# Two transformer layers with differential, latent and cross attention plus squared-ReLU MLPs

A Trainium2 kernel in Tile, and a series of changes to it. Each change is traced through the code, then its result is given.

The kernel carries 256 tokens in two tiles through two layers: differential attention, cross attention and an MLP, then latent attention, cross attention and an MLP. Weights and activations are split into a high part, cast on ScalarE, and a low part, subtracted on VectorE, and TensorE multiplies them in three passes into PSUM banks. Some matrix products use a scheme of seven block products in place of eight. Python generators, run as `Task`, each yield an estimated wait, so that evacuations, rotations, softmax steps and transposes are written between the matmuls. Tile orders the accesses and gives slots by tag: `raw`, `whi`, `wlo`, `unit`, `ev`, `a` and `bank`.

## The inputs

The reference program's inputs, by name, type and shape:

~~~text
x: float32 [1, 256, 2048]
mem: float32 [1, 256, 2048]
positions: int32 [1, 256]
attn_norm: float32 [2, 2048]
cross_norm: float32 [2, 2048]
mlp_norm: float32 [2, 2048]
mem_norm: float32 [2048]
final_norm: float32 [2048]
da_wqkv: float32 [1, 2048, 6144]
da_lambda: float32 [1, 4, 128]
da_subln: float32 [1, 256]
da_wo: float32 [1, 2048, 2048]
mla_wdown: float32 [1, 2048, 1088]
mla_q_norm: float32 [1, 512]
mla_kv_norm: float32 [1, 512]
mla_wuq: float32 [1, 512, 3072]
mla_wukv: float32 [1, 512, 4096]
mla_wo: float32 [1, 2048, 2048]
ca_wq: float32 [2, 2048, 512]
ca_wkv: float32 [2, 2048, 1024]
ca_wo: float32 [2, 512, 2048]
mlp_wup: float32 [2, 2048, 8192]
mlp_wdown: float32 [2, 8192, 2048]
~~~

## The kernel

This version passes the check below. Parts that the changes do not touch are left out, as marked.

~~~python
import math
from contextlib import ExitStack
import numpy as np
import concourse.bass as bass
import concourse.tile as tile
from concourse import mybir
from concourse._compat import with_exitstack
F32 = mybir.dt.float32
F32R = mybir.dt.float32r
I32 = mybir.dt.int32
AF = mybir.ActivationFunctionType
ALU = mybir.AluOpType
AX = mybir.AxisListType
P = 128
D = 2048
S = 256
NT = 2
CH = 512
EPS = 1e-6
WARM = 13
RAWS = 7
MLP_BLOCKS = 8
SEVEN = (1, 2, 3, 4, 5, 6, 7)
EVS = 7
T_EV, T_TURN, T_ROT, T_SM, T_SQ, T_ADD, T_NORM, T_LAT = 2.6, 2.6, 12.0, 6.5, 4.4, 2.2, 6.5, 6.0
NEG = -1.0e30
LAMBDA_INIT = 0.8 - 0.6 * math.exp(-0.3 * 0)
SC_DA = 1.0 / math.sqrt(128)
SC_MLA = 1.0 / math.sqrt(192)
SC_CA = 1.0 / math.sqrt(128)
DA_ROT, MLA_ROPE = 32, 64
NF = DA_ROT // 2 + MLA_ROPE // 2
G_ATTN, G_CROSS, G_MLP, G_MEM, G_Q, G_KV, G_SUB, NG = 0, 32, 64, 96, 112, 116, 120, 122
C_ID, C_MASK, C_FREQ, NC_ = 0, 128, 256, 256 + NF
@with_exitstack
def trunk(ctx, tc, x, xT, mem, memT, positions, gcols, gfinal, lam_vecs, consts, W, out):
    nc = tc.nc
    def pool(name, bufs, space=None):
        kw = {"space": space} if space else {}
        return ctx.enter_context(tc.tile_pool(name=name, bufs=bufs, **kw))
    keep = pool("keep", 1)
    wraw = pool("wraw", RAWS)
    whalf = pool("whalf", 4)
    units = pool("units", 12)
    work = pool("work", 2)
    small = pool("small", 3)
    banks = pool("banks", 8, bass.MemoryType.PSUM)
    serial = [0]
    def nm(s):
        serial[0] += 1
        return f"{s}_{serial[0]}"
    def unit():
        return units.tile([P, 2, 4, S], F32R, tag="unit", name=nm("unit"))
    def bank(tag="ax"):
        return banks.tile([P, CH], F32, tag="bank", name=nm(tag))
# ... lines 56 to 59 left out
        def __init__(self, gen):
            self.gen = gen
            self.done = False
            self.waits = None
            self.ready = clock[0]
            self.serial = serial[0]
            side.append(self)
            self.step()
# ... lines 68 to 98 left out
    class Held:
        def __init__(self, tile):
            self.tile = tile
            self.tasks = []
        def run(self, gen):
            self.tasks.append(Task(gen))
            return self
        def get(self, half, kk, t):
            return self.tile[:, half, kk, t * P : (t + 1) * P]
        def __getitem__(self, i):
            return self.tile[i]
    def side_bank():
        while not free_banks[0]:
            yield 0.5
        free_banks[0] -= 1
        return bank()
    def give_back():
        free_banks[0] += 1
    def mmul(o, stationary, moving, start, stop, alone=True):
        n = 1
        for d in moving.shape[1:]:
# ... lines 120 to 122 left out
    def flip(o, src):
        clock[0] += 0.109
        nc.tensor.transpose(o, src, ident)
    def f32(ap):
        return ap.bitcast(F32)
    def load(dst, src, queue=None):
        tc.keep_in_program_order((queue or nc.sync).dma_start(dst, src))
    def in_turn(ins):
        tc.stamp_issue_order_token(ins.ins, "weights")
        return ins
    def raw_tile():
        return wraw.tile([P, 4 * CH], F32, tag="raw", name=nm("raw"))
    def split_weights(src, width, pieces=2, loads=1, queue=None):
        raw = raw_tile()
        n = 4 * width
        m = n // loads
        for i in range(loads):
            load(raw[:, i * m : (i + 1) * m], src[:, i * m : (i + 1) * m], queue)
        return halves_of(raw, n, pieces)
    class split_pieces:
        def __init__(self, raw, n, pieces):
            self.raw, self.n, self.m, self.i = raw, n, n // pieces, 0
            self.halves = []
        def next(self):
            m, i = self.m, self.i
            at = i * m % (self.n // 2)
            if at == 0:
                self.halves.append([whalf.tile([P, 2 * CH], F32R, tag=tag, name=nm(tag)) for tag in ("whi", "wlo")])
            hi, lo = (w[:, at : at + m] for w in self.halves[-1])
            r = self.raw[:, i * m : (i + 1) * m]
            nc.scalar.copy(hi, r)
            in_turn(nc.vector.tensor_tensor(lo, r, f32(hi), ALU.subtract))
            self.i += 1
    def halves_of(raw, n=4 * CH, pieces=2):
        split = split_pieces(raw, n, pieces)
        for _ in range(pieces):
            split.next()
        return split.halves
    plan = []
    ready = []
    begun = []
    AHEAD = 4
    def fill():
        while len(ready) < AHEAD and plan:
            job = plan.pop(0)
            if callable(job) and job not in begun:
                job.begin()
            if plan and callable(plan[0]):
                begun.append(plan[0])
                plan[0].begin()
            if callable(job):
                ready.append(job())
# ... lines 175 to 188 left out
    def unit_part(o, a, h, hi, lo, t, first, last):
# ... lines 190 to 198 left out
        pump()
    def matmul_chunk(acts, width=CH, turns=False):
        ps = [bank("mm") for _ in range(NT)]
        n = len(acts)
        def part(u, h, hi, lo, t):
            unit_part(ps[t][:, :width], acts[u], h, hi, lo, t, u == 0, u == n - 1)
        def ready_unit(u):
            need(acts[u].tasks)
        for u in range(n - 2 if turns else n):
            for h, (hi, lo) in enumerate(take()):
                ready_unit(u)
                for t in range(NT):
                    part(u, h, hi, lo, t)
        if turns:
            parts = [(u, h, *w) for u in (n - 2, n - 1) for h, w in enumerate(take())]
            for u in (n - 2, n - 1):
                ready_unit(u)
            for t in range(NT):
                for p in parts:
                    part(*p, t)
        return ps
    def chunk_T(acts, dst):
        ps = [bank("mm") for _ in range(2)]
        n = len(acts)
        for u in range(n):
            for h, (hi, lo) in enumerate(take()):
                need(acts[u].tasks)
                for i in range(4):
                    o = ps[i // 2][:, i % 2 * S : (i % 2 + 1) * S]
                    for k in range(2):
                        kk = 2 * h + k
                        at = slice(k * CH + i * P, k * CH + (i + 1) * P)
                        ah, al = acts[u][:, 0, kk, :], acts[u][:, 1, kk, :]
                        first = u == 0 and kk == 0 and i % 2 == 0
                        last = u == n - 1 and kk == 3 and i % 2 == 1
                        mmul(o, hi[:, at], ah, first, False, False)
                        mmul(o, hi[:, at], al, False, False, False)
                        mmul(o, lo[:, at], ah, False, last, False)
                pump()
        def task():
            for p in range(2):
                pair_T(dst, p, ps[p])
            yield T_TURN
        dst.run(task())
    def pair_T(dst, p, ps):
        hi = dst[:, 0, 2 * p : 2 * p + 2, :]
        src = ps.rearrange("p (h q) -> p h q", h=2)
        nc.scalar.copy(hi, src)
        nc.vector.tensor_tensor(dst[:, 1, 2 * p : 2 * p + 2, :], src, f32(hi), ALU.subtract)
    def mm3(o, sh, sl, mh, ml, start, stop):
        mmul(o, sh, mh, start, False)
        mmul(o, sh, ml, False, False)
        mmul(o, sl, mh, False, stop)
    const = work.tile([P, NC_], F32, tag="ev", name="const", padded_shape=[P, CH], bufs=EVS)
    g = keep.tile([P, NG], F32, name="g")
    pos = keep.tile([P, NT], I32, name="pos")
    lamv = work.tile([P, 4, P], F32, tag="ev", name="lamv", bufs=EVS)
    xs = [keep.tile([P, D], F32, name=f"x{t}") for t in range(NT)]
    identr = keep.tile([P, P], F32R, name="identr")
    ident = f32(identr)
    maskr = keep.tile([P, P], F32R, name="maskr")
    mhalf = keep.tile([P, 1], F32, name="mhalf")
    nc.vector.memset(mhalf, -0.5)
    def split(dst, t, src):
        n = src.shape[1]
        hi = dst[:, 0, :n, t * P : (t + 1) * P]
        nc.scalar.copy(hi, src)
        nc.vector.tensor_tensor(dst[:, 1, :n, t * P : (t + 1) * P], src, f32(hi), ALU.subtract)
    def scaled(src, cols):
        tmp = work.tile([P, 4, P], F32, tag="ev", name=nm("xg"), bufs=EVS)
        nc.vector.tensor_tensor(tmp, src, cols.unsqueeze(2).broadcast_to([P, 4, P]), ALU.mult)
        return tmp
    def transpose4(src, pt):
        for k in range(4):
            flip(pt[:, k * P : (k + 1) * P], src[:, k * P : (k + 1) * P])
        return pt.rearrange("p (k t) -> p k t", k=4)
    def given_unit(src, u, gcol, pieces=None):
        dst = Held(unit())
        rows = raw_tile().rearrange("p (k t) -> p k t", t=S)
        for k, n in ((0, 1), (1, 1), (2, 2)) if pieces else ((0, 2), (2, 2)):
            load(rows[:, k : k + n], src[:, 4 * u + k : 4 * u + k + n, :])
            if pieces and k == 0:
                load(g, gcols)
            for i in range(k, k + n):
                if pieces:
                    pieces.next()
                raw, hi, gain = rows[:, i], dst[:, 0, i], g[:, gcol + 4 * u + i : gcol + 4 * u + i + 1]
                nc.scalar.activation(hi, raw, AF.Copy, scale=gain)
                nc.vector.scalar_tensor_tensor(dst[:, 1, i], raw, gain, f32(hi), ALU.mult, ALU.subtract)
        return dst
    def sum_squares(acc, src):
        junk = work.tile([P, CH], mybir.dt.bfloat16, tag="junk", name=nm("junk"), bufs=1)
        nc.scalar.activation(junk[:, : src.shape[1]], src, AF.Square, accum_out=acc)
    def rsqrt_mean(ss, n, count, extra=None):
        r = small.tile([P, 4], F32, tag="rs", name=nm("rs"))
        nc.vector.tensor_scalar(r[:, :n], ss, 1.0 / count, EPS, ALU.mult, ALU.add)
        nc.gpsimd.tensor_tensor(r[:, :n], r[:, :n], mhalf.broadcast_to([P, n]), ALU.pow)
        return r
    def row_norm(ss, count):
        tot = small.tile([P, 1], F32, tag="tot", name=nm("tot"))
        nc.vector.tensor_reduce(tot, ss, AX.X, ALU.add)
        return rsqrt_mean(tot, 1, count)
    def times(r, c, keep_name):
        o = small.tile([P, 1], F32, tag="times", name=nm(keep_name))
        nc.vector.tensor_scalar(o, r, c, None, ALU.mult)
        return o
    class Stream:
        def __init__(self, gcol):
            self.gcol = gcol
            self.units = {}
            self.ss = [small.tile([P, 4], F32, tag="ss", name=nm("ss"), bufs=6) for _ in range(NT)]
# ... lines 310 to 313 left out
            def task():
                sum_squares(self.ss[t][:, c : c + 1], xc)
                yield T_ADD
                pt = transpose4(xc, ps)
                split(self.units[c], t, scaled(pt, g[:, self.gcol + 4 * c : self.gcol + 4 * c + 4]))
                yield T_TURN
            self.units[c].run(task())
        def done(self):
            self.rstd = [row_norm(self.ss[t], D)[:, 0:1] for t in range(NT)]
            return [self.units[c] for c in range(4)]
    class Forms(Stream):
        def __init__(self, gcol):
            super().__init__(gcol)
            self.raw = [raw_tile().rearrange("p (k t) -> p k t", t=P) for _ in range(NT)]
            self.forms = {}
        def form(self, key):
            if key not in self.forms:
                self.forms[key] = Held(unit().rearrange("p a k (h t) -> p a (k h) t", t=P))
            return self.forms[key]
        def pieces(self, key):
            f = self.form(key)
            return f.tasks, lambda half, kk: f[:, half, kk]
# ... lines 336 to 342 left out
            def task():
                sum_squares(self.ss[t][:, c : c + 1], xc)
                yield T_ADD
                pt = transpose4(xc, ps)
                rows = self.raw[t][:, 4 * c : 4 * c + 4]
                cols = g[:, self.gcol + 4 * c : self.gcol + 4 * c + 4]
                nc.vector.tensor_tensor(rows, pt, cols.unsqueeze(2).broadcast_to([P, 4, P]), ALU.mult)
                self.halves((t, c // 2), c % 2, rows)
                yield T_TURN
# ... lines 352 to 369 left out
        def done(self):
            self.rstd = [row_norm(self.ss[t], D)[:, 0:1] for t in range(NT)]
            keys = ("s1", "s2", "s3", "s4")
            task = Task(self.sums())
            for key in keys:
                self.form(key).tasks.append(task)
            return self
        def unit_of(self, u):
            return FormUnit(self, u)
    class GivenForms(Forms):
        def __init__(self, units):
            self.units = units
            self.forms = {}
            task = Task(self.sums())
            for key in ("s1", "s2", "s3", "s4"):
                self.form(key).tasks.append(task)
        def sums(self):
            for x in range(2):
                rows = f32(unit()).rearrange("p a k t -> p (a k) t")
                for h in range(2):
                    part = self.units[2 * h + x].tile
                    in_turn(nc.vector.tensor_tensor(rows[:, 4 * h : 4 * h + 4], f32(part[:, 0]), f32(part[:, 1]), ALU.add))
                    yield T_TURN
                views = [rows[:, 4 * h : 4 * h + 4, t * P : (t + 1) * P] for t in range(NT) for h in range(2)]
                for _ in self.sums_of(x, *views):
                    yield T_TURN
        def pieces(self, key):
            if key in self.forms:
                return super().pieces(key)
            t, h = key
            return [], lambda half, kk: self.units[2 * h + kk // 4].get(half, kk % 4, t)
    class FormUnit:
        def __init__(self, forms, u):
            self.tiles = [forms.form((t, u // 2)) for t in range(NT)]
            self.at = 4 * (u % 2)
            self.tasks = [k for f in self.tiles for k in f.tasks]
        def get(self, half, kk, t):
            return self.tiles[t][:, half, self.at + kk]
    def add_residual(t, c, ps):
        xc = xs[t][:, c * CH : (c + 1) * CH]
        nc.vector.tensor_tensor(xc, xc, ps, ALU.add)
    def evacuate(ps, scale):
        e = work.tile([P, CH], F32, tag="ev", name=nm("ev"), bufs=EVS)
        nc.scalar.activation(e[:, : ps.shape[1]], ps, AF.Copy, scale=scale)
        return e
    def rope(view, cos, sin, heads, half):
        a, b = view[:, :, 0:half], view[:, :, half : 2 * half]
        c = cos.unsqueeze(1).broadcast_to([P, heads, half])
        s = sin.unsqueeze(1).broadcast_to([P, heads, half])
        m = [work.tile([P, heads, half], F32, tag=f"rope{i}", name=nm("rope"), padded_shape=[P, 4, 32], bufs=1) for i in range(2)]
        n = [work.tile([P, heads, half], F32, tag=f"rope{i + 2}", name=nm("rope"), padded_shape=[P, 4, 32], bufs=1) for i in range(2)]
        e = nc.gpsimd
        e.tensor_tensor(m[0], a, c, ALU.mult)
        e.tensor_tensor(m[1], b, s, ALU.mult)
        e.tensor_tensor(n[0], b, c, ALU.mult)
        e.tensor_tensor(n[1], a, s, ALU.mult)
        e.tensor_tensor(a, m[0], m[1], ALU.subtract)
        e.tensor_tensor(b, n[0], n[1], ALU.add)
    def heads_T(ps, t, scale, dst, rot=None, spare=False, given=None, given_wait=0.0):
        def task():
            while given and not given():
                yield 0.5
            e = evacuate(ps, scale() if given else scale)
            if rot:
                cos, sin, heads, half = rot
                rope(e.rearrange("p (h d) -> p h d", h=heads), cos, sin, heads, half)
            yield T_ROT + given_wait if rot else T_EV
            b = ps
            if spare:
                b = yield from side_bank()
            split(dst, t, transpose4(e, b))
            if spare:
                give_back()
            yield T_TURN
        dst.run(task())
    def values(ps, t, scale, dst):
        hi = dst[:, 0, 2 * t : 2 * t + 2, :].rearrange("p a b -> p (a b)")
        lo = dst[:, 1, 2 * t : 2 * t + 2, :].rearrange("p a b -> p (a b)")
        if scale is None:
            nc.scalar.copy(hi, ps)
            nc.vector.tensor_tensor(lo, ps, f32(hi), ALU.subtract)
            return
        nc.scalar.activation(hi, ps, AF.Copy, scale=scale)
        nc.vector.scalar_tensor_tensor(lo, ps, scale, f32(hi), ALU.mult, ALU.subtract)
    def val(v, half, kb, lo, n):
        return v[:, half, 2 * kb : 2 * kb + 2, :].rearrange("p a b -> p (a b)")[:, lo : lo + n]
    def softmax(sb, n, scale=None):
        w = CH // n
        nmax = small.tile([P, 4], F32, tag="nmax", name=nm("nmax"))
        ssum = small.tile([P, 4], F32, tag="ssum", name=nm("ssum"))
        pr = work.tile([P, CH], F32, tag="ev", name=nm("p"), bufs=EVS)
        nc.vector.tensor_reduce(nmax[:, :n], sb.rearrange("p (n k) -> p n k", n=n), AX.X, ALU.max, negate=True)
        if scale is not None:
            nc.vector.tensor_scalar(nmax[:, :n], nmax[:, :n], scale, None, ALU.mult)
        for i in range(n):
            nc.scalar.activation(
                pr[:, i * w : (i + 1) * w], sb[:, i * w : (i + 1) * w], AF.Exp,
                bias=nmax[:, i : i + 1], scale=1.0 if scale is None else scale, accum_out=ssum[:, i : i + 1],
            )
        rs = small.tile([P, 4], F32, tag="rsum", name=nm("rsum"))
        nc.vector.reciprocal(rs[:, :n], ssum[:, :n])
        return pr, rs
    def prob_T(src, n, pt):
        for i in range(n):
            flip(pt[:, i * P : (i + 1) * P], src[:, i * P : (i + 1) * P])
        o = raw_tile().bitcast(F32R)[:, : 2 * CH].rearrange("p (a c) -> p a c", a=2)
        nc.scalar.copy(o[:, 0, : n * P], pt[:, : n * P])
        nc.vector.tensor_tensor(o[:, 1, : n * P], pt[:, : n * P], f32(o[:, 0, : n * P]), ALU.subtract)
        return o
    def scores(sb, blocks, nk, t, causal):
        m = len(blocks)
        view = sb[:, : m * nk].rearrange("p (m k) -> p m k", m=m)
        masked = causal and nk == P
        if masked:
            mmul(view, identr, maskr.unsqueeze(1).broadcast_to([P, m, P]), True, False)
        for b, pairs in enumerate(blocks):
            n = len(pairs)
            for i, (q, qi, mh, ml) in enumerate(pairs):
                qs = slice(t * P, (t + 1) * P)
                end = b == m - 1 if masked else not causal
                mm3(view[:, b], q[:, 0, qi, qs], q[:, 1, qi, qs], mh, ml, i == 0 and not masked, i == n - 1 and end)
            if causal and not masked:
                mmul(view[:, b, t * P :], identr, maskr, False, True)
    def attend4(score_pairs, inputs, v, dst, causal, row_scale=None):
        pTs = [raw_tile().bitcast(F32R).rearrange("p (a b c d) -> p a b c d", a=2, b=2, c=2) for _ in range(2)]
        def probs(t, heads, nk):
            sb = yield from side_bank()
            scores(sb, [score_pairs(h, nk) for h in heads], nk, t, False)
            if causal:
                view = sb[:, : len(heads) * nk].rearrange("p (m k) -> p m k", m=len(heads))[:, :, t * P :]
                nc.vector.tensor_tensor(view, view, f32(maskr).unsqueeze(1).broadcast_to([P, len(heads), P]), ALU.add)
            pr, rs = softmax(sb, len(heads), row_scale and row_scale[t])
            nc.vector.tensor_tensor(
                pr.rearrange("p (h k) -> p h k", k=nk), pr.rearrange("p (h k) -> p h k", k=nk),
                rs[:, : len(heads)].unsqueeze(2).broadcast_to([P, len(heads), nk]), ALU.mult,
            )
            yield T_SM
            pt = transpose4(pr, sb)
            nb = nk // P
            for p in range(heads[0] // 2, heads[-1] // 2 + 1):
                at = (2 * p - heads[0]) * nb
                src = pt[:, at : at + 2 * nb].rearrange("p (h b) q -> p h b q", b=nb)
                hi = pTs[p][:, 0, :, :nb, t * P : (t + 1) * P]
                nc.scalar.copy(hi, src)
                nc.vector.tensor_tensor(pTs[p][:, 1, :, :nb, t * P : (t + 1) * P], src, f32(hi), ALU.subtract)
            give_back()
            yield T_TURN
        def weighted(po, p, i, kb, passes, first, last):
            vt = v() if callable(v) else v
            q = slice(kb * P if causal else 0, S)
            o = po[:, i * S : (i + 1) * S][:, q]
            for j, (sv, sp) in enumerate(passes):
                mmul(
                    o, val(vt, sv, kb, (2 * p + i) * P, P), pTs[p][:, sp, i, kb, q],
                    first and j == 0, last and j == len(passes) - 1,
                )
        def result(p, po):
            pair_T(dst, p, po)
        PASSES = ((0, 0), (0, 1), (1, 0))
        def task():
            for i in inputs:
                yield i
            blocks = []
            if causal:
                blocks.append(Task(probs(0, range(4), P)))
                yield 2.7
            for p in range(2):
                for t in range(1 if causal else 0, NT):
                    blocks.append(Task(probs(t, range(2 * p, 2 * p + 2), S)))
                    yield 1.3
            for b in blocks:
                yield b
            if causal:
                for p in range(2):
                    po = yield from side_bank()
                    for i in range(2):
                        for kb in range(2):
                            weighted(po, p, i, kb, PASSES, kb == 0, kb == 1)
                    result(p, po)
                    give_back()
                    yield 1.3
            else:
                pos_ = []
                for p in range(2):
                    pos_.append((yield from side_bank()))
                while not v():
                    yield 0.5
                for kb, passes in ((0, PASSES), (1, PASSES[:2]), (1, PASSES[2:])):
                    for p in range(2):
                        for i in range(2):
                            weighted(pos_[p], p, i, kb, passes, kb == 0 and i == 0, passes == PASSES[2:] and i == 1)
                for p in range(2):
                    result(p, pos_[p])
                    give_back()
            yield T_TURN
        dst.run(task())
    def attend_diff(q, k, v, dst, coef, subcols, slack):
        def block(t, heads, out):
# ... lines 568 to 574 left out
            a = work.tile([P, S], F32, tag="a", name=nm("a"))
# ... lines 576 to 598 left out
        def normed(t, blocks, out):
# ... lines 600 to 602 left out
            ss = small.tile([P, 2], F32, tag="ss2", name=nm("ss2"))
# ... lines 604 to 606 left out
            os = work.tile([P, CH], F32, tag="ev", name=nm("os"), bufs=EVS)
# ... lines 608 to 617 left out
        def task():
            for i in q.tasks + k.tasks:
                yield i
            yield slack
            out = [[], []]
            b0 = Task(block(0, (0, 1), out[0]))
            yield 4.0
            b1 = Task(block(1, (0,), out[1]))
            n0 = Task(normed(0, [b0], out[0]))
            yield 4.0
            b2 = Task(block(1, (1,), out[1]))
            yield Task(normed(1, [b1, b2], out[1]))
            yield n0
        dst.run(task())
    def plan_k(name, n, width=CH, start=0):
        plan.extend((name, start + i, width) for i in range(n))
    def plan_rows(name, g):
        plan.extend((name, 4 * c + g, CH) for c in range(4))
    def plan_cross(l):
        plan_k(f"ca_wq{l}", 4)
        plan_k(f"ca_wkv{l}", 4, start=4)
        plan_k(f"ca_wo{l}", 4)
    def plan_mlp(l):
        plan.extend(j for line in mlp_lines[l] for item in line for j in item.jobs)
    class Chunk:
        def __init__(self, l, kind, halves, c=0):
            self.kind, self.halves, self.c = kind, halves, c
            if kind == "up":
                ((b, h),) = halves
                self.all = [(f"mlp_wup{l}", 4 * (2 * b + h) + u, CH) for u in range(4)]
            else:
                self.all = [(f"mlp_wdown{l}", 8 * b + 2 * c + h, CH) for b, h in halves]
        def items(self):
            return [Item(self, u, [job]) for u, job in enumerate(self.all)]
    class Item:
        def __init__(self, of, u, jobs):
            self.of, self.u, self.jobs = of, u, jobs
    class Seven:
        ORDER = "p1", "p5", "p3", "p7", "p2", "p6", "p4"
        A = {"p1": (0, 0), "p2": (0, 1), "p3": "s4", "p4": (1, 1), "p5": "s1", "p6": "s2", "p7": "s3"}
        B = {"p1": (0, 0), "p2": (1, 0), "p3": (1, 1)}
        ADDED = {"p7": ("p6", (0, 0)), "p6": ("p4", (1, 0))}
        def __init__(self, name, chunk, b=None):
            self.name, self.chunk, self.b = name, chunk, b
            self.raw = {}
            self.banks = {}
        def source(self, i, j, x):
            return W[self.name][4 * (self.chunk + j) + 2 * i + x]
        def fetch(self, i, j, x):
            raw = raw_tile()
            load(raw, self.source(i, j, x))
            return raw
# ... lines 670 to 680 left out
        def added(self, o, block, x):
            tc.keep_in_program_order(nc.gpsimd.dma_start(o, self.source(*block, x), accum_op=ALU.add))
# ... lines 683 to 696 left out
        def items(self):
            return [Item(self, (p, x), [self.job(p, x)]) for p in self.ORDER for x in range(2)]
        def products(self, a, u, copied, out):
# ... lines 700 to 714 left out
            if x == 0:
                return
            def add(o, p, q, op=ALU.add):
                nc.vector.tensor_tensor(o, p, q, op)
            def row(tag):
                return work.tile([P, CH], F32, tag="ev", name=nm(tag), bufs=EVS)
# ... lines 721 to 748 left out
        def spent(self, p, x):
            if p == "p5":
                self.added(self.raw["p7", x], (1, 1), x)
            super().spent(p, x)
    def mlp_line(l):
        def up(b, h):
            return Chunk(l, "up", [(b, h)]).items()
        def both(b):
            return [(b, 1), (b, 0)] if b else [(b, 0), (b, 1)]
# ... lines 758 to 776 left out
        for b in SEVEN:
# ... lines 778 to 784 left out
            held = by["p4"]
        extra = len(rest) - len(pairs) - 5
        for n, (p, (x0, x1)) in enumerate(pairs):
            line.append(x0)
            if p == "p3" and extra > 0 and n > 6:
                line.append(rest.pop(0))
                extra -= 1
# ... lines 792 to 794 left out
    mlp_lines = {l: mlp_line(l) for l in range(2)}
    def diff_line(gi):
        values_of = lambda g: [("da_wqkv", 12 * g + 8 + u, CH) for u in range(4)]
        others = values_of(0) if gi == 0 else [("da_wo", 4 * c + gi - 1, CH) for c in range(4)]
        others = [Item(None, None, [job]) for job in others + values_of(gi + 1)]
        seven = Chained("da_wqkv", 3 * (gi + 1)).items()
        line, others = (others[:1], others[1:]) if gi else (others[:2], others[2:])
        for n in (1, 1, 1, 0, 1, 2, 1) if gi else (1, 1, 0, 0, 1, 2, 1):
            line += seven[:2] + others[:n]
            del seven[:2], others[:n]
        return line
    diff_lines = [diff_line(gi) for gi in range(3)]
    plan_k("da_wqkv", 8)
    for line in diff_lines:
        plan.extend(j for item in line for j in item.jobs)
    plan_rows("da_wo", 2)
    plan_k("ca_wkv0", 4)
    plan_rows("da_wo", 3)
    plan_cross(0)
    plan_mlp(0)
    plan_k("mla_wdown", 8, 3 * P)
    plan_k("mla_wdown_end", 4, 320)
    def plan_q(gi):
        plan.append(("mla_uq_rope", gi, 256))
        plan.append(("mla_uq", gi, CH))
    plan_q(0)
    for gi in range(4):
        if gi > 1:
            plan_rows("mla_wo", gi - 2)
        if gi == 0:
            plan_q(1)
        plan_k("mla_ukv", 2, start=2 * gi)
        if 0 < gi < 3:
            plan_q(gi + 1)
    plan_rows("mla_wo", 2)
    plan_k("ca_wkv1", 4)
    plan_rows("mla_wo", 3)
    plan_cross(1)
    plan_mlp(1)
    first = raw_tile()
    for i in range(4):
        load(first[:, i * CH : (i + 1) * CH], W["da_wqkv"][0][:, i * CH : (i + 1) * CH], nc.scalar)
    plan.pop(0)
    warm = keep.tile([P, 1], F32, name="warm")
    nc.scalar.activation(warm, mhalf, AF.Exp)
    blank = work.tile([P, CH], mybir.dt.bfloat16, tag="junk", name="blank", bufs=1)
    nc.vector.memset(blank, 0.0)
    idle = bank()
    for _ in range(WARM):
        nc.tensor.matmul(idle, blank[:, :P], blank, start=True, stop=True)
    acts = []
    norm = Stream(G_ATTN)
    pieces = split_pieces(first, 4 * CH, 4)
    ready.append(pieces.halves)
    for u in range(4):
        acts.append(given_unit(xT, u, G_ATTN, pieces if u == 0 else None))
        if 0 < u < 3:
            ready.append(split_weights(W["da_wqkv"][u], CH, loads=2))
            plan.pop(0)
    posf = keep.tile([P, NT], F32, name="posf")
    cos = keep.tile([P, NT, NF], F32, name="cos")
    sin = keep.tile([P, NT, NF], F32, name="sin")
    ang, turn = (
        work.tile([P, 4, 32], F32, tag=f"rope{i}", name=n, bufs=1)
# ... lines 859 to 861 left out
    lp = work.tile([P, 2, P], F32, tag="a", name="lp")
    ls = keep.tile([P, 2], F32, name="ls")
    coef = keep.tile([P, 4], F32, name="coef")
    gsub = keep.tile([P, 4], F32, name="gsub")
    gq = keep.tile([P, 4], F32, name="gq")
# ... lines 867 to 871 left out
    def first_norm():
        x_pieces(6, 2)
        load(lamv, lam_vecs)
        norm.rstd = [row_norm(norm.ss[t], D)[:, 0:1] for t in range(NT)]
        da_scales.append(keep2(norm.rstd, SC_DA, "rq"))
        da_scales.append(keep2(norm.rstd, 1.0, "r1"))
        lambdas()
    def tables():
# ... lines 880 to 882 left out
        MAGIC = 1.5 * 2.0**23
        PI_LE = 3.1415925
# ... lines 885 to 909 left out
    def mem_norm():
        for t in range(NT):
            ss = small.tile([P, 4], F32, tag="ss", name=nm("ss"), bufs=6)
# ... lines 913 to 917 left out
            k = keep.tile([P, 1], F32, name=nm("memr"))
            nc.vector.tensor_copy(k, r[:, 0:1])
            mem_rstd.append(k)
    def keep2(rs, scale, tag):
        o = []
        for t in range(NT):
            k = small.tile([P, 1], F32, tag=tag, name=nm(tag), bufs=4)
            nc.vector.tensor_scalar(k, rs[t], scale, None, ALU.mult)
            o.append(k)
        return o
# ... lines 928 to 933 left out
    def mem_values(m):
        mv = unit()
        ps = matmul_chunk(m, turns=True)
        for t in range(NT):
            values(ps[t], t, mem_rstd[t], mv)
        return mv
    def project_out(acts_o, gcol):
        nxt = Forms(gcol)
        for c in range(4):
            ps = matmul_chunk(acts_o)
            for t in range(NT):
                add_residual(t, c, ps[t])
                nxt.feed(c, t, ps[t])
        return nxt
# ... lines 948 to 956 left out
    def attention(project_q, project_kv, attend, gcol):
# ... lines 958 to 960 left out
        held = ahead.pop(0) + project_kv(0)
        for gi in range(4):
            o = Held(unit())
            attend(held, o)
            if last is not None:
                project_group(last, each=(lambda c: m.append(given_unit(memT, c, G_MEM))) if gi == 3 else None)
            if gi < 3:
                held = ahead.pop(0) + project_kv(gi + 1)
            if gi < 2:
                ahead.append(project_q(gi + 2))
            last = o
        mk = mem_keys(m)
        nxt = Stream(gcol)
        project_group(last, nxt)
        return nxt, m, mk
    def cross(l, norm, m, mk):
        a = norm.done()
        rq = keep2(norm.rstd, SC_CA, "rq")
        q = Held(unit())
        chunk_T(a, q)
        o = Held(unit())
        mv = []
        attend4(
            lambda h, nk: [(q, h, mk[:, 0, h, :], mk[:, 1, h, :])], q.tasks + mk.tasks,
            lambda: mv[0] if mv else None, o, False, rq,
        )
        mv.append(mem_values(m))
        return project_out([o], G_MLP + 16 * l)
    def mlp(l, norm, gnext):
        a = norm.done()
        rstd = keep2(norm.rstd, 1.0, "r1")
        hid = {}
        copied = {}
        def out(b, c, t, src, r, wait):
# ... lines 995 to 997 left out
            def task():
                nc.scalar.activation(r, src, AF.Relu, scale=rstd[t])
                nc.scalar.activation(r, r, AF.Square)
                yield wait
                pt = yield from side_bank()
                split(dst, t, transpose4(r, pt))
                yield T_TURN
                give_back()
            dst.run(task())
        def finish_chunk(of, ps, nxt):
            for t in range(NT):
                if of.kind == "up":
                    r = work.tile([P, CH], F32, tag="ev", name=nm("ev"), bufs=EVS)
# ... lines 1011 to 1015 left out
        def acts_of(of):
            if of.kind == "up":
                return [a.unit_of(u) for u in range(4)]
            return [hid[k] for k in of.halves]
# ... lines 1020 to 1049 left out
        def last(nxt):
            free_banks[0] += limit
            run(end, nxt)
# ... lines 1053 to 1059 left out
    def tables_in():
        load(const, consts)
        load(pos, positions)
        x_pieces(0, 2)
    def forms_of_x():
        made.append(GivenForms(acts))
# ... lines 1066 to 1069 left out
    hd = DA_ROT // 2
    def rotation(t):
        return cos[:, t, :hd], sin[:, t, :hd], 4, hd
    def chunk_steps(units_in, finish):
# ... lines 1074 to 1083 left out
    def value_steps(dst):
        def finish(ps):
            v = unit()
            for t in range(NT):
                values(ps[t], t, da_scales[1][t], v)
            dst.append(v)
        yield from chunk_steps(acts, finish)
    def output_steps(o):
        for c in range(4):
            def finish(ps):
                for t in range(NT):
                    add_residual(t, c, ps[t])
            yield from chunk_steps([o], finish)
    def rotated_T(src, r, t, i, dst, free):
        nc.scalar.activation(r, src, AF.Copy, scale=da_scales[i][t])
        rope(r.rearrange("p (h d) -> p h d", h=4), *rotation(t))
        def task():
            yield T_ROT + 4.0
            while not free():
                yield 0.5
            b = yield from side_bank()
            split(dst, t, transpose4(r, b))
            give_back()
            yield T_TURN
        dst.run(task())
    def attend_group(q, k, v, slack):
        o = Held(unit())
        attend_diff(q, k, lambda: v[0] if v else None, o, coef, gsub, slack)
        return o
    q, k = Held(unit()), Held(unit())
    for i, dst in enumerate((q, k)):
        ps = matmul_chunk(acts)
        for t in range(NT):
            heads_T(ps[t], t, lambda i=i, t=t: da_scales[i][t], dst, rotation(t), given=lambda: da_scales, given_wait=8.0 if i else 12.0, spare=True)
    v, before, copied = [], None, {}
    free_banks[0] -= 1
    for gi, line in enumerate(diff_lines):
        o = attend_group(q, k, v, 5.0)
        nq, nk, nv = Held(unit()), Held(unit()), []
        other = value_steps(v) if gi == 0 else output_steps(before)
        other_then = value_steps(nv)
        def produced(t, c, src, r, o=o, pair=(nq, nk)):
            rotated_T(src, r, t, c, pair[c], lambda: all(task.done for task in o.tasks))
        for item in line:
            if item.of is not None:
# ... lines 1129 to 1131 left out
        next(other_then, 0)
        q, k, v, before = nq, nk, nv, o
    free_banks[0] += 1
    o = attend_group(q, k, v, 0.0)
    m = []
    def memory_unit(c):
        if c == 1:
            mem_norm()
        m.append(given_unit(memT, c, G_MEM))
    project_group(before, each=memory_unit)
    mk = mem_keys(m)
    norm = Stream(G_CROSS)
    project_group(o, norm)
    norm = cross(0, norm, m, mk)
    norm = mlp(0, norm, G_ATTN + 16)
    acts = norm.done()
    rk = keep2(norm.rstd, 1.0, "r1")
    hm = MLA_ROPE // 2
    krope = Held(raw_tile().bitcast(F32R)[:, : 4 * S].rearrange("p (a k t) -> p a k t", a=2, k=2))
    LAT = 3 * P
    def latent_piece(es, at, ps, lo, n):
        for t in range(NT):
            nc.scalar.activation(es[t][:, at : at + n], ps[t][:, lo : lo + n], AF.Copy, scale=rk[t])
    def latent(es, gcols):
        dst = Held(unit())
        def task(t):
            yield T_LAT
            b = yield from side_bank()
            split(dst, t, scaled(transpose4(es[t], b), gcols))
            give_back()
            yield T_TURN
        for t in range(NT):
            ss = small.tile([P, 1], F32, tag="ssl", name=nm("ssl"))
            sum_squares(ss, es[t])
            r = rsqrt_mean(ss, 1, CH)
            nc.scalar.activation(es[t], es[t], AF.Copy, scale=r[:, 0:1])
            dst.run(task(t))
        return dst
    def latent_rows():
        return [work.tile([P, CH], F32, tag="ev", name=nm("lat"), bufs=EVS) for _ in range(NT)]
    eq, ekv = latent_rows(), latent_rows()
    ps = matmul_chunk(acts, LAT)
    latent_piece(eq, 0, ps, 0, LAT)
    ps = matmul_chunk(acts, LAT)
    latent_piece(eq, LAT, ps, 0, CH - LAT)
    latent_piece(ekv, 0, ps, CH - LAT, 2 * LAT - CH)
    cq = latent(eq, gq)
    ps = matmul_chunk(acts, 320)
    latent_piece(ekv, 2 * LAT - CH, ps, 0, 2 * P)
    ropes = []
    for t in range(NT):
        e = work.tile([P, 2, P], F32, tag="a", name=nm("kr"))
        nc.vector.memset(e, 0.0)
        nc.scalar.activation(e[:, 0, 0:64], ps[t][:, 2 * P : 2 * P + 64], AF.Copy, scale=rk[t])
        ropes.append(e)
    ckv = latent(ekv, g[:, G_KV : G_KV + 4])
    def shared_key():
        for t in range(NT):
            e = ropes[t]
            rope(e[:, 0:1, 0:64], cos[:, t, hd:], sin[:, t, hd:], 1, hm)
            nc.vector.tensor_copy(e[:, 1, 64:128], e[:, 0, 0:64])
        yield T_ROT
# ... lines 1194 to 1201 left out
        yield T_TURN
    def project_q(gi):
        qr, q = Held(unit()[:, :, :2]), Held(unit())
        ps = matmul_chunk([cq], 256)
        def rotated(ps):
            es = []
            for t in range(NT):
                e = evacuate(ps[t][:, :256], 1.0)
                rope(e[:, :256].rearrange("p (h d) -> p h d", h=4), cos[:, t, hd:], sin[:, t, hd:], 4, hm)
                es.append(e)
            yield T_ROT
# ... lines 1213 to 1225 left out
        return [qr, q]
    def project_kv(gi):
        k, v = Held(unit()), unit()
        chunk_T([ckv], k)
# ... lines 1230 to 1247 left out
    ss = [small.tile([P, 4], F32, tag="ss", name=nm("ss"), bufs=6) for _ in range(NT)]
# ... lines 1249 to 1266 left out
def _pack(w, cols=None, width=CH):
    if cols is not None:
        w = w[:, cols]
    K, N = w.shape
# ... lines 1271 to 1273 left out
def _pack_down(w):
    return np.concatenate([_pack(b) for b in np.split(w, MLP_BLOCKS)])
# ... lines 1276 to 1317 left out
def build(a, w):
# ... lines 1319 to 1321 left out
    def dram(name, v):
        arrays[f"in_{name}_dram"] = v
        return nc.dram_tensor(f"in_{name}_dram", v.shape, mybir.dt.from_np(v.dtype), kind="ExternalInput").ap()
    args = [dram(k, a[k]) for k in ("x", "xT", "mem", "memT", "positions", "gcols", "gfinal", "lam_vecs", "consts")]
    weights = {k: dram(k, v) for k, v in w.items()}
    o = nc.dram_tensor("out_0_dram", (S, D), F32, kind="ExternalOutput").ap()
# ... lines 1328 to 1336 left out
~~~

## The check

Each version is built for the chip and then run in the instruction-level simulator with its race detector on. The run must end, and the outputs must be finite and agree with the reference within bounds. A version can fail by a data race (a PSUM bank conflict among them), a semaphore race, a deadlock, NaN or inf, wrong values, a read of memory that it has not written, or a refusal by the build. The simulator fills memory that was never written with NaN and refuses most reads of bytes that still belong to an earlier tile. Tile gives a tile its slot at its first write; tiles of one tag take their slots in the order in which the code first writes them, while other ready work may be reordered; a deadlock over slots is found when the kernel is built.

## Change 1, to the kernel above

~~~diff
--- before.py
+++ after.py
@@ -21,7 +21,7 @@
 RAWS = 7
 MLP_BLOCKS = 8
 SEVEN = (1, 2, 3, 4, 5, 6, 7)
-EVS = 7
+EVS = 4
 T_EV, T_TURN, T_ROT, T_SM, T_SQ, T_ADD, T_NORM, T_LAT = 2.6, 2.6, 12.0, 6.5, 4.4, 2.2, 6.5, 6.0
 NEG = -1.0e30
 LAMBDA_INIT = 0.8 - 0.6 * math.exp(-0.3 * 0)
@@ -130,6 +130,8 @@
     def in_turn(ins):
         tc.stamp_issue_order_token(ins.ins, "weights")
         return ins
+    def opening(ins):
+        tc.stamp_issue_order_token(ins.ins, "opening")
     def raw_tile():
         return wraw.tile([P, 4 * CH], F32, tag="raw", name=nm("raw"))
     def split_weights(src, width, pieces=2, loads=1, queue=None):
@@ -143,6 +145,7 @@
         def __init__(self, raw, n, pieces):
             self.raw, self.n, self.m, self.i = raw, n, n // pieces, 0
             self.halves = []
+            self.placed = None
         def next(self):
             m, i = self.m, self.i
             at = i * m % (self.n // 2)
@@ -150,7 +153,9 @@
                 self.halves.append([whalf.tile([P, 2 * CH], F32R, tag=tag, name=nm(tag)) for tag in ("whi", "wlo")])
             hi, lo = (w[:, at : at + m] for w in self.halves[-1])
             r = self.raw[:, i * m : (i + 1) * m]
-            nc.scalar.copy(hi, r)
+            cast = nc.scalar.copy(hi, r)
+            if self.placed:
+                self.placed(cast)
             in_turn(nc.vector.tensor_tensor(lo, r, f32(hi), ALU.subtract))
             self.i += 1
     def halves_of(raw, n=4 * CH, pieces=2):
@@ -283,11 +288,13 @@
                 if pieces:
                     pieces.next()
                 raw, hi, gain = rows[:, i], dst[:, 0, i], g[:, gcol + 4 * u + i : gcol + 4 * u + i + 1]
-                nc.scalar.activation(hi, raw, AF.Copy, scale=gain)
+                part = nc.scalar.activation(hi, raw, AF.Copy, scale=gain)
+                if pieces:
+                    opening(part)
                 nc.vector.scalar_tensor_tensor(dst[:, 1, i], raw, gain, f32(hi), ALU.mult, ALU.subtract)
         return dst
     def sum_squares(acc, src):
-        junk = work.tile([P, CH], mybir.dt.bfloat16, tag="junk", name=nm("junk"), bufs=1)
+        junk = work.tile([P, CH], mybir.dt.bfloat16, tag="a", name=nm("junk"))
         nc.scalar.activation(junk[:, : src.shape[1]], src, AF.Square, accum_out=acc)
     def rsqrt_mean(ss, n, count, extra=None):
         r = small.tile([P, 4], F32, tag="rs", name=nm("rs"))
@@ -417,14 +424,13 @@
         c = cos.unsqueeze(1).broadcast_to([P, heads, half])
         s = sin.unsqueeze(1).broadcast_to([P, heads, half])
         m = [work.tile([P, heads, half], F32, tag=f"rope{i}", name=nm("rope"), padded_shape=[P, 4, 32], bufs=1) for i in range(2)]
-        n = [work.tile([P, heads, half], F32, tag=f"rope{i + 2}", name=nm("rope"), padded_shape=[P, 4, 32], bufs=1) for i in range(2)]
         e = nc.gpsimd
-        e.tensor_tensor(m[0], a, c, ALU.mult)
+        e.tensor_tensor(m[0], a, s, ALU.mult)
         e.tensor_tensor(m[1], b, s, ALU.mult)
-        e.tensor_tensor(n[0], b, c, ALU.mult)
-        e.tensor_tensor(n[1], a, s, ALU.mult)
-        e.tensor_tensor(a, m[0], m[1], ALU.subtract)
-        e.tensor_tensor(b, n[0], n[1], ALU.add)
+        e.tensor_tensor(a, a, c, ALU.mult)
+        e.tensor_tensor(b, b, c, ALU.mult)
+        e.tensor_tensor(a, a, m[1], ALU.subtract)
+        e.tensor_tensor(b, b, m[0], ALU.add)
     def heads_T(ps, t, scale, dst, rot=None, spare=False, given=None, given_wait=0.0):
         def task():
             while given and not given():
@@ -837,7 +843,7 @@
     plan.pop(0)
     warm = keep.tile([P, 1], F32, name="warm")
     nc.scalar.activation(warm, mhalf, AF.Exp)
-    blank = work.tile([P, CH], mybir.dt.bfloat16, tag="junk", name="blank", bufs=1)
+    blank = work.tile([P, CH], mybir.dt.bfloat16, tag="a", name="blank")
     nc.vector.memset(blank, 0.0)
     idle = bank()
     for _ in range(WARM):
@@ -845,6 +851,7 @@
     acts = []
     norm = Stream(G_ATTN)
     pieces = split_pieces(first, 4 * CH, 4)
+    pieces.placed = opening
     ready.append(pieces.halves)
     for u in range(4):
         acts.append(given_unit(xT, u, G_ATTN, pieces if u == 0 else None))
@@ -1114,7 +1121,7 @@
     for i, dst in enumerate((q, k)):
         ps = matmul_chunk(acts)
         for t in range(NT):
-            heads_T(ps[t], t, lambda i=i, t=t: da_scales[i][t], dst, rotation(t), given=lambda: da_scales, given_wait=8.0 if i else 12.0, spare=True)
+            heads_T(ps[t], t, lambda i=i, t=t: da_scales[i][t], dst, rotation(t), given=lambda: da_scales, given_wait=8.0 if i else 12.0 + 3.0 * t, spare=True)
     v, before, copied = [], None, {}
     free_banks[0] -= 1
     for gi, line in enumerate(diff_lines):
~~~

The change cuts `EVS` from 7 to 4, moves the `junk` and `blank` tiles to tag `a`, makes `rope` work in place with two temporaries, orders the opening casts by a token and lengthens one wait. Two things are to be checked: whether `latent`'s `junk` can get an `a` slot while `ropes` hold theirs, and whether four `ev` slots cover all rows live together.

`latent` calls `sum_squares`, whose `junk` tile now has `tag="a"` in pool `work`, with `bufs=2`. Just before `ckv = latent(ekv, ...)` the loop over `NT` writes two `kr` tiles of that tag. Their readers, `rope`, `tensor_copy` and the turn into `krope` after `yield T_ROT`, belong to `shared_key`, which runs only after that call. At the first `junk` of `ckv`, two of two slots are held.

That `junk` is the output of the Square that fills `ss`. Without it there is no `rsqrt_mean`, no scaled `ekv[0]` and no transpose in `latent`'s task, which waits 6.0. `shared_key` starts later and waits 12.0, so its transposes stand behind on TensorE. Only they free the `kr` slots. Weights pile up too: two chunks of two halves fill four `whi` slots.

In `ev`, `eq` and `ekv` take four of four, and each `scaled` row follows the transposes that free an `eq` or `ekv` row. The circle is in tag `a`: a deadlock.

Verdict: it deadlocks.

Result: the version deadlocked.

~~~text
DeadlockException: Deadlock detected!
Tile junk_2008_10393 (needed by I-10394, InstActivation from kernel.py::298) is waiting for a slot of tag 'a' of pool 'work' (bufs=2); all of that tag's slots are held by kr_2004_10385, kr_2005_10388.
Tile whi_2018_10412 (needed by I-10414, InstTensorCopy from kernel.py::156) is waiting for a slot of tag 'whi' of pool 'whalf' (bufs=4); all of that tag's slots are held by whi_1995_10317, whi_1997_10321, whi_2000_10351, whi_2002_10355.
If the tiles on a line above must be live at the same time, raise bufs= for their tag or give some of them another tag.
  line 1340, in kernel: nc, arrays = build(*_layout(inputs))
  line 1335, in build: with tile.TileContext(nc, schedule_with_timeline_sim=True) as tc, tc.manual_schedule(engines={mybir.EngineType.PE}):
~~~

## Change 2, to the kernel above

~~~diff
--- before.py
+++ after.py
@@ -417,14 +417,13 @@
         c = cos.unsqueeze(1).broadcast_to([P, heads, half])
         s = sin.unsqueeze(1).broadcast_to([P, heads, half])
         m = [work.tile([P, heads, half], F32, tag=f"rope{i}", name=nm("rope"), padded_shape=[P, 4, 32], bufs=1) for i in range(2)]
-        n = [work.tile([P, heads, half], F32, tag=f"rope{i + 2}", name=nm("rope"), padded_shape=[P, 4, 32], bufs=1) for i in range(2)]
         e = nc.gpsimd
-        e.tensor_tensor(m[0], a, c, ALU.mult)
+        e.tensor_tensor(m[0], a, s, ALU.mult)
         e.tensor_tensor(m[1], b, s, ALU.mult)
-        e.tensor_tensor(n[0], b, c, ALU.mult)
-        e.tensor_tensor(n[1], a, s, ALU.mult)
-        e.tensor_tensor(a, m[0], m[1], ALU.subtract)
-        e.tensor_tensor(b, n[0], n[1], ALU.add)
+        e.tensor_tensor(a, a, c, ALU.mult)
+        e.tensor_tensor(b, b, c, ALU.mult)
+        e.tensor_tensor(a, a, m[1], ALU.subtract)
+        e.tensor_tensor(b, b, m[0], ALU.add)
     def heads_T(ps, t, scale, dst, rot=None, spare=False, given=None, given_wait=0.0):
         def task():
             while given and not given():
@@ -977,12 +976,14 @@
         a = norm.done()
         rq = keep2(norm.rstd, SC_CA, "rq")
         q = Held(unit())
-        chunk_T(a, q)
+        ps = matmul_chunk(a)
+        for t in range(NT):
+            heads_T(ps[t], t, rq[t], q)
         o = Held(unit())
         mv = []
         attend4(
             lambda h, nk: [(q, h, mk[:, 0, h, :], mk[:, 1, h, :])], q.tasks + mk.tasks,
-            lambda: mv[0] if mv else None, o, False, rq,
+            lambda: mv[0] if mv else None, o, False,
         )
         mv.append(mem_values(m))
         return project_out([o], G_MLP + 16 * l)
~~~

The change makes `rope` rotate in place with two temporaries, and has `cross` produce `q` through `matmul_chunk` and `heads_T` with `rq`, no longer passing `rq` to `attend4`. Two things are to be checked: whether every product in `rope` reads `a` and `b` before they are overwritten, and whether `q` arrives in the layout `scores` reads with `rq` applied exactly once.

`rope` first writes `m[0]` as `a*s` and `m[1]` as `b*s`, while `a` and `b` are as given. Then `a` becomes `a*c` and `b` becomes `b*c`; each reads only the view that it overwrites, element for element. The last two lines give `a*c - b*s` and `b*c + a*s`. All four products therefore use the original values.

In `cross`, `matmul_chunk(a)` leaves the tokens of tile `t` on the partitions and four heads of 128 columns along the row. It calls `take()` four times, matching the four `ca_wq` jobs. `heads_T` has `evacuate` multiply each token's row by `rq[t]`, and `transpose4` writes back into `ps` after that read. `split` stores head `k` at `dst[:, 0, k, t * P : (t + 1) * P]`, and `scores` reads `q[:, 0, qi, qs]` with `qi` equal to the head.

`row_scale` stays `None`, so `softmax` uses scale 1.0 and `rq` enters once. Both tasks are in `q.tasks` before `attend4` receives the list.

Verdict: it passes the check.

Result: the version passed the check.

## Change 3, on top of change 2

~~~diff
--- before.py
+++ after.py
@@ -976,14 +976,12 @@
         a = norm.done()
         rq = keep2(norm.rstd, SC_CA, "rq")
         q = Held(unit())
-        ps = matmul_chunk(a)
-        for t in range(NT):
-            heads_T(ps[t], t, rq[t], q)
+        chunk_T(a, q)
         o = Held(unit())
         mv = []
         attend4(
             lambda h, nk: [(q, h, mk[:, 0, h, :], mk[:, 1, h, :])], q.tasks + mk.tasks,
-            lambda: mv[0] if mv else None, o, False,
+            lambda: mv[0] if mv else None, o, False, rq,
         )
         mv.append(mem_values(m))
         return project_out([o], G_MLP + 16 * l)
~~~

The change has `cross` produce `q` through `chunk_T` again, unscaled, and passes `rq` to `attend4` as the row scale of `softmax`. Two things are to be checked: whether `softmax` applies `rq[t]` alike to the negated maximum and to the exponent's input, and whether the two column groups that `chunk_T` accumulates in one bank start and stop without disturbing each other.

`scores` takes `q[:, 0, qi, qs]` as the stationary operand, so the partitions of `sb` are the 128 tokens of tile `t`, and `rq[t]` is a `[P, 1]` value per token. `softmax` reduces with `negate=True`, multiplies `nmax` by `scale`, and then runs Exp with `bias=nmax` and the same `scale`. The exponent is `rq[t] * (s - max)`. `chunk_T` and `pair_T` apply no scale, so `rq` enters once.

In `chunk_T` each of the two banks holds two groups of `S` = 256 fp32 columns, together 512, one whole bank. `first` is true only for `u == 0`, `kk == 0` and an even `i`, which is the first matmul written to that bank. The Trainium skill's PSUM page says that such a start clears the written-bits of the whole bank, and that a matmul without it overwrites where the bit is clear and adds where it is set.

The odd group starts later, on disjoint columns, with `False`: its first pass overwrites and all later ones add. No second start clears the even group's bits, and both sums are complete.

Verdict: it passes the check.

Result: the version passed the check.

## Change 4, on top of change 3

~~~diff
--- before.py
+++ after.py
@@ -1113,7 +1113,7 @@
     for i, dst in enumerate((q, k)):
         ps = matmul_chunk(acts)
         for t in range(NT):
-            heads_T(ps[t], t, lambda i=i, t=t: da_scales[i][t], dst, rotation(t), given=lambda: da_scales, given_wait=8.0 if i else 12.0, spare=True)
+            heads_T(ps[t], t, lambda i=i, t=t: da_scales[i][t], dst, rotation(t), given=lambda: da_scales, given_wait=8.0 if i else 12.0 + 3.0 * t, spare=True)
     v, before, copied = [], None, {}
     free_banks[0] -= 1
     for gi, line in enumerate(diff_lines):
~~~

The change lengthens the wait between rotation and transpose for the second token tile of the first `q`, whose `given_wait` goes from 12.0 to 15.0, leaving `k` at 8.0. Two things are to be checked: whether the `ev` slots suffice for the rows that stay live through the longer wait, and whether `attend_diff` reads `q` only after both of its `heads_T` tasks have finished.

Each `heads_T` task takes one `ev` row in `evacuate` and keeps it until `transpose4(e, b)`. The first `q` and `k` hold two rows each. `const` and `lamv` share the tag, which makes six rows for `EVS = 7`. `diff_lines[0]` opens with two value items, and `values` writes into a `unit()` without an `ev` row. The `os` row of `attend_diff` belongs to a task that first waits for `q` and `k`. The longer yield puts four transposes and a `split` later in the code order. They need the row itself and a bank from `side_bank()`, and no row written after it. `const` and `lamv` are set-up rows, whose results go to `keep` tiles such as `identr`, `cos`, `sin` and `coef`, so their slots come back for the rows that `row` gives out later.

For the second place, `heads_T` ends in `dst.run(task())`, so two tasks stand in `q.tasks` and two in `k.tasks` before `attend_group(q, k, v, 5.0)` is called. The task in `attend_diff` begins with `for i in q.tasks + k.tasks:` and `yield i`, then yields `slack`, and only then starts its first `block`. Tile 1 of `q` now yields 12.0 + 15.0 = 27.0, and that loop still covers it. Both halves of `q` are written before they are read.

Verdict: it passes the check.

Result: the version passed the check.

## Change 5, on top of change 3

~~~diff
--- before.py
+++ after.py
@@ -130,6 +130,8 @@
     def in_turn(ins):
         tc.stamp_issue_order_token(ins.ins, "weights")
         return ins
+    def opening(ins):
+        tc.stamp_issue_order_token(ins.ins, "opening")
     def raw_tile():
         return wraw.tile([P, 4 * CH], F32, tag="raw", name=nm("raw"))
     def split_weights(src, width, pieces=2, loads=1, queue=None):
@@ -143,6 +145,7 @@
         def __init__(self, raw, n, pieces):
             self.raw, self.n, self.m, self.i = raw, n, n // pieces, 0
             self.halves = []
+            self.placed = None
         def next(self):
             m, i = self.m, self.i
             at = i * m % (self.n // 2)
@@ -150,7 +153,9 @@
                 self.halves.append([whalf.tile([P, 2 * CH], F32R, tag=tag, name=nm(tag)) for tag in ("whi", "wlo")])
             hi, lo = (w[:, at : at + m] for w in self.halves[-1])
             r = self.raw[:, i * m : (i + 1) * m]
-            nc.scalar.copy(hi, r)
+            cast = nc.scalar.copy(hi, r)
+            if self.placed:
+                self.placed(cast)
             in_turn(nc.vector.tensor_tensor(lo, r, f32(hi), ALU.subtract))
             self.i += 1
     def halves_of(raw, n=4 * CH, pieces=2):
@@ -283,7 +288,9 @@
                 if pieces:
                     pieces.next()
                 raw, hi, gain = rows[:, i], dst[:, 0, i], g[:, gcol + 4 * u + i : gcol + 4 * u + i + 1]
-                nc.scalar.activation(hi, raw, AF.Copy, scale=gain)
+                part = nc.scalar.activation(hi, raw, AF.Copy, scale=gain)
+                if pieces:
+                    opening(part)
                 nc.vector.scalar_tensor_tensor(dst[:, 1, i], raw, gain, f32(hi), ALU.mult, ALU.subtract)
         return dst
     def sum_squares(acc, src):
@@ -844,6 +851,7 @@
     acts = []
     norm = Stream(G_ATTN)
     pieces = split_pieces(first, 4 * CH, 4)
+    pieces.placed = opening
     ready.append(pieces.halves)
     for u in range(4):
         acts.append(given_unit(xT, u, G_ATTN, pieces if u == 0 else None))
@@ -1113,7 +1121,7 @@
     for i, dst in enumerate((q, k)):
         ps = matmul_chunk(acts)
         for t in range(NT):
-            heads_T(ps[t], t, lambda i=i, t=t: da_scales[i][t], dst, rotation(t), given=lambda: da_scales, given_wait=8.0 if i else 12.0, spare=True)
+            heads_T(ps[t], t, lambda i=i, t=t: da_scales[i][t], dst, rotation(t), given=lambda: da_scales, given_wait=8.0 if i else 12.0 + 3.0 * t, spare=True)
     v, before, copied = [], None, {}
     free_banks[0] -= 1
     for gi, line in enumerate(diff_lines):
~~~

The change stamps the scalar-engine casts of the first weight pieces and first `given_unit` with an `opening` order token, and lengthens the wait of the second `q` tile. Two things are to be checked: whether the stamped order agrees with the order of the loads and the `weights` token, and whether the `ev` slots suffice for the rows live through the longer wait.

`given_unit` for `u == 0` goes through `i` = 0 to 3, calling `pieces.next()` and then the activation. The token therefore stamps eight ScalarE instructions: cast 0, part 0, up to cast 3, part 3. Cast `i` reads the quarter of `first` that load `i` of four fills. Part `i` reads `rows[:, i]`, loaded as blocks 0, 1 and 2 to 3, and `g`, whose load is issued after block 0. The `weights` token is on VectorE's subtractions, also in order 0 to 3, and each reads the `hi` of its own cast; no cast reads a `lo`. `at` runs 0, 512, 0, 512, so the pieces take two of four `whi` slots. The orders agree and no stamped instruction waits for a later one.

The longer yield keeps one `ev` row of `q` until its transposes. Two rows of `q`, two of `k`, `const` and `lamv` make six for `EVS = 7`. The first two items of `diff_lines[0]` are values, which use a `unit()` and no `ev` row. Each of the six has its slot, and those of `const` and `lamv`, set-up rows whose results go to `keep` tiles, come back for the rows that follow.

Verdict: it passes the check.

Result: the version passed the check.

## Change 6, on top of change 3

~~~diff
--- before.py
+++ after.py
@@ -130,6 +130,8 @@
     def in_turn(ins):
         tc.stamp_issue_order_token(ins.ins, "weights")
         return ins
+    def opening(ins):
+        tc.stamp_issue_order_token(ins.ins, "opening")
     def raw_tile():
         return wraw.tile([P, 4 * CH], F32, tag="raw", name=nm("raw"))
     def split_weights(src, width, pieces=2, loads=1, queue=None):
@@ -143,6 +145,7 @@
         def __init__(self, raw, n, pieces):
             self.raw, self.n, self.m, self.i = raw, n, n // pieces, 0
             self.halves = []
+            self.placed = None
         def next(self):
             m, i = self.m, self.i
             at = i * m % (self.n // 2)
@@ -150,7 +153,9 @@
                 self.halves.append([whalf.tile([P, 2 * CH], F32R, tag=tag, name=nm(tag)) for tag in ("whi", "wlo")])
             hi, lo = (w[:, at : at + m] for w in self.halves[-1])
             r = self.raw[:, i * m : (i + 1) * m]
-            nc.scalar.copy(hi, r)
+            cast = nc.scalar.copy(hi, r)
+            if self.placed:
+                self.placed(cast)
             in_turn(nc.vector.tensor_tensor(lo, r, f32(hi), ALU.subtract))
             self.i += 1
     def halves_of(raw, n=4 * CH, pieces=2):
@@ -283,11 +288,13 @@
                 if pieces:
                     pieces.next()
                 raw, hi, gain = rows[:, i], dst[:, 0, i], g[:, gcol + 4 * u + i : gcol + 4 * u + i + 1]
-                nc.scalar.activation(hi, raw, AF.Copy, scale=gain)
+                part = nc.scalar.activation(hi, raw, AF.Copy, scale=gain)
+                if pieces:
+                    opening(part)
                 nc.vector.scalar_tensor_tensor(dst[:, 1, i], raw, gain, f32(hi), ALU.mult, ALU.subtract)
         return dst
     def sum_squares(acc, src):
-        junk = work.tile([P, CH], mybir.dt.bfloat16, tag="junk", name=nm("junk"), bufs=1)
+        junk = work.tile([P, CH], mybir.dt.bfloat16, tag="a", name=nm("junk"))
         nc.scalar.activation(junk[:, : src.shape[1]], src, AF.Square, accum_out=acc)
     def rsqrt_mean(ss, n, count, extra=None):
         r = small.tile([P, 4], F32, tag="rs", name=nm("rs"))
@@ -836,7 +843,7 @@
     plan.pop(0)
     warm = keep.tile([P, 1], F32, name="warm")
     nc.scalar.activation(warm, mhalf, AF.Exp)
-    blank = work.tile([P, CH], mybir.dt.bfloat16, tag="junk", name="blank", bufs=1)
+    blank = work.tile([P, CH], mybir.dt.bfloat16, tag="a", name="blank")
     nc.vector.memset(blank, 0.0)
     idle = bank()
     for _ in range(WARM):
@@ -844,6 +851,7 @@
     acts = []
     norm = Stream(G_ATTN)
     pieces = split_pieces(first, 4 * CH, 4)
+    pieces.placed = opening
     ready.append(pieces.halves)
     for u in range(4):
         acts.append(given_unit(xT, u, G_ATTN, pieces if u == 0 else None))
@@ -1113,7 +1121,7 @@
     for i, dst in enumerate((q, k)):
         ps = matmul_chunk(acts)
         for t in range(NT):
-            heads_T(ps[t], t, lambda i=i, t=t: da_scales[i][t], dst, rotation(t), given=lambda: da_scales, given_wait=8.0 if i else 12.0, spare=True)
+            heads_T(ps[t], t, lambda i=i, t=t: da_scales[i][t], dst, rotation(t), given=lambda: da_scales, given_wait=8.0 if i else 12.0 + 3.0 * t, spare=True)
     v, before, copied = [], None, {}
     free_banks[0] -= 1
     for gi, line in enumerate(diff_lines):
@@ -1146,6 +1154,7 @@
     acts = norm.done()
     rk = keep2(norm.rstd, 1.0, "r1")
     hm = MLA_ROPE // 2
+    kraw = raw_tile()
     krope = Held(raw_tile().bitcast(F32R)[:, : 4 * S].rearrange("p (a k t) -> p a k t", a=2, k=2))
     LAT = 3 * P
     def latent_piece(es, at, ps, lo, n):
~~~

The change orders the opening casts by a token, moves `junk` and `blank` to tag `a`, lengthens one wait and calls `raw_tile()` for a `kraw` that nothing uses. Two things are to be checked: whether the unwritten `kraw` leaves the `raw` slots to the other tiles, and whether `latent`'s `junk` can get an `a` slot while `ropes` hold theirs.

`kraw = raw_tile()` only names a tile. Tile gives a slot at the first write, and no line writes `kraw`, so the seven `raw` slots stay with `krope`, the weights and the rest. The `kr` rows are still `work.tile([P, 2, P], F32, tag="a", ...)`.

Tag `a` has `bufs=2`, and the loop over `NT` writes two `kr` tiles. The next call, `latent(ekv, ...)`, runs `sum_squares`, whose `junk` is now a third tile of tag `a`. The `kr` tiles are read by `shared_key`, which runs after that call: `rope`, `tensor_copy`, and the turn into `krope` behind `yield T_ROT`.

The circle closes in four steps. `junk` needs a slot that only the end of the `kr` reads gives back. Those transposes wait 12.0 and stand on TensorE behind `ckv`'s, which wait 6.0. `ckv`'s transposes need `ekv[0]` scaled by `rsqrt_mean` of `ss`. `ss` comes from the activation that writes `junk`. `tc.manual_schedule` keeps TensorE's matmuls and transposes in the order written, so it stops there, two weight chunks keep all four `whi` slots, and the build deadlocks.

Verdict: it deadlocks.

Result: the version deadlocked.

~~~text
DeadlockException: Deadlock detected!
Tile junk_2009_10394 (needed by I-10395, InstActivation from kernel.py::298) is waiting for a slot of tag 'a' of pool 'work' (bufs=2); all of that tag's slots are held by kr_2005_10386, kr_2006_10389.
Tile whi_2019_10413 (needed by I-10415, InstTensorCopy from kernel.py::156) is waiting for a slot of tag 'whi' of pool 'whalf' (bufs=4); all of that tag's slots are held by whi_1996_10318, whi_1998_10322, whi_2001_10352, whi_2003_10356.
If the tiles on a line above must be live at the same time, raise bufs= for their tag or give some of them another tag.
  line 1341, in kernel: nc, arrays = build(*_layout(inputs))
  line 1336, in build: with tile.TileContext(nc, schedule_with_timeline_sim=True) as tc, tc.manual_schedule(engines={mybir.EngineType.PE}):
~~~

## Change 7, on top of change 3

~~~diff
--- before.py
+++ after.py
@@ -493,11 +493,8 @@
         pTs = [raw_tile().bitcast(F32R).rearrange("p (a b c d) -> p a b c d", a=2, b=2, c=2) for _ in range(2)]
         def probs(t, heads, nk):
             sb = yield from side_bank()
-            scores(sb, [score_pairs(h, nk) for h in heads], nk, t, False)
-            if causal:
-                view = sb[:, : len(heads) * nk].rearrange("p (m k) -> p m k", m=len(heads))[:, :, t * P :]
-                nc.vector.tensor_tensor(view, view, f32(maskr).unsqueeze(1).broadcast_to([P, len(heads), P]), ALU.add)
-            pr, rs = softmax(sb, len(heads), row_scale and row_scale[t])
+            scores(sb, [score_pairs(h, nk) for h in heads], nk, t, causal)
+            pr, rs = softmax(sb, len(heads))
             nc.vector.tensor_tensor(
                 pr.rearrange("p (h k) -> p h k", k=nk), pr.rearrange("p (h k) -> p h k", k=nk),
                 rs[:, : len(heads)].unsqueeze(2).broadcast_to([P, len(heads), nk]), ALU.mult,
@@ -523,7 +520,10 @@
                     first and j == 0, last and j == len(passes) - 1,
                 )
         def result(p, po):
-            pair_T(dst, p, po)
+            hi = dst[:, 0, 2 * p : 2 * p + 2, :]
+            src = po.rearrange("p (h q) -> p h q", h=2)
+            nc.scalar.copy(hi, src)
+            nc.vector.tensor_tensor(dst[:, 1, 2 * p : 2 * p + 2, :], src, f32(hi), ALU.subtract)
         PASSES = ((0, 0), (0, 1), (1, 0))
         def task():
             for i in inputs:
@@ -813,19 +813,17 @@
     plan_mlp(0)
     plan_k("mla_wdown", 8, 3 * P)
     plan_k("mla_wdown_end", 4, 320)
-    def plan_q(gi):
+    def plan_mla(gi):
         plan.append(("mla_uq_rope", gi, 256))
         plan.append(("mla_uq", gi, CH))
-    plan_q(0)
-    for gi in range(4):
-        if gi > 1:
-            plan_rows("mla_wo", gi - 2)
-        if gi == 0:
-            plan_q(1)
-        plan_k("mla_ukv", 2, start=2 * gi)
-        if 0 < gi < 3:
-            plan_q(gi + 1)
-    plan_rows("mla_wo", 2)
+        plan.append(("mla_ukv", 2 * gi, CH))
+        plan.append(("mla_ukv", 2 * gi + 1, CH))
+    plan_mla(0)
+    plan_mla(1)
+    for gi in range(1, 4):
+        plan_rows("mla_wo", gi - 1)
+        if gi < 3:
+            plan_mla(gi + 1)
     plan_k("ca_wkv1", 4)
     plan_rows("mla_wo", 3)
     plan_cross(1)
~~~

The change masks causal scores inside `scores`, calls `softmax` in `attend4` without a row scale, writes `pair_T` out inline in `result` and regroups the MLA weight plan under `plan_mla`. Two things are to be checked: whether the planned order of `mla_uq_rope`, `mla_uq`, `mla_ukv` and `mla_wo` is the order `attention` takes them in, and whether `cross`'s scores are scaled by `rq` exactly once.

In `attention`, `ahead.pop(0)` runs once before the loop and, with `gi < 3`, three more times, while `ahead.append(project_q(gi + 2))` runs twice. So `project_q(0)` and `project_q(1)` both take weights before `project_kv(0)`. The new plan reads `mla_uq_rope` 0, `mla_uq` 0, `mla_ukv` 0, `mla_ukv` 1, `mla_uq_rope` 1. Two jobs go to each `project_q`, and `chunk_T([ckv], k)` in `project_kv(0)` takes the fifth job, of width 256.

Such a job has 4 * 256 = 1024 columns, cut into two pieces of 512. Each `whi` tile is `2 * CH` = 1024 columns wide, so only columns 0 to 511 are written. `chunk_T` reads `hi[:, at]` from `k * CH + i * P`; with `k` = 1 that is column 512 onward. With four `whi` slots and two halves per job, the fifth job's first half lies where the third job's was, and the read meets bytes of that earlier tile.

A second fault is that `attend4` ignores `row_scale`, so `cross` never applies `rq`. That would show only when outputs are compared; the read is refused during the run.

Verdict: it reads memory that it has not written, or goes out of bounds.

Result: the version read memory that it had not written, or went out of bounds.

~~~text
RuntimeError: Attempt to read data for sbuf tensor whi_2018_10408 (id: 1811) accessed memory that's potentially conflicting with
  - whi_1995_10313 (line 150, id: 1790)
~~~
